# A change to a kernel

A Trainium2 kernel in Tile. Each change is traced through the code before it is run; then its result is given, and at the end why.

## The inputs

From the reference program:

~~~python
D_MODEL = 1024
BATCH = 1
SEQ = 512
DEPTH = 2
GRID_W = 64
CTX_LEN = 256
HEAD_DIM = 64
N_HEADS = D_MODEL // HEAD_DIM
HEADS_A = N_HEADS // 2
HEADS_B = N_HEADS - HEADS_A
GQA_GROUP = 4
KV_A = HEADS_A // GQA_GROUP
KV_B = HEADS_B // GQA_GROUP
WINDOW = 128
Q_BLOCK = 128
HEADS_C = D_MODEL // (2 * HEAD_DIM)
FFN_HIDDEN = ((8 * D_MODEL // 3 + 255) // 256) * 256
ROPE_THETA = 10000.0
EPS = 1e-6
NEG_INF = -1e30
N_EVEN = (DEPTH + 1) // 2
N_ODD = DEPTH // 2
EVEN_IN = (HEADS_A + 2 * KV_A + HEADS_B + 2 * KV_B) * HEAD_DIM
EVEN_OUT = (HEADS_A + HEADS_B) * HEAD_DIM
ODD_IN = 3 * 2 * HEADS_C * HEAD_DIM
ODD_OUT = HEADS_C * 2 * HEAD_DIM
kernel_name = "hybrid_dit_window_axial_diff_prefix"
_drawn_inputs = setup_inputs
def setup_inputs(seed: int = 0) -> dict:
    key = jax.random.key(seed)
    ks = jax.random.split(key, 26)
    f32 = jnp.float32
    def nrm(k, shape, s):
        return jax.random.normal(k, shape, f32) * s
    def gain(k, shape):
        return 1.0 + 0.02 * jax.random.normal(k, shape, f32)
    D, F, d = D_MODEL, FFN_HIDDEN, HEAD_DIM
    return {
        "x": nrm(ks[0], (BATCH, SEQ, D), 1.0),
        "c": nrm(ks[1], (BATCH, D), 1.0),
        "ctx": nrm(ks[2], (BATCH, CTX_LEN, D), 1.0),
        "c_ctx": nrm(ks[3], (D,), 1.0),
        "mod_w": nrm(ks[4], (DEPTH, D, 6 * D), 0.5 * D ** -0.5),
        "mod_b": nrm(ks[5], (DEPTH, 6 * D), 0.02),
        "norm_mix_w": gain(ks[6], (DEPTH, D)),
        "norm_ffn_w": gain(ks[7], (DEPTH, D)),
        "ev_w_in": nrm(ks[8], (N_EVEN, D, EVEN_IN), D ** -0.5),
        "ev_w_out": nrm(ks[9], (N_EVEN, EVEN_OUT, D), EVEN_OUT ** -0.5),
        "ev_qn_a": gain(ks[10], (N_EVEN, d)),
        "ev_kn_a": gain(ks[11], (N_EVEN, d)),
        "ev_qn_b": gain(ks[12], (N_EVEN, d)),
        "ev_kn_b": gain(ks[13], (N_EVEN, d)),
        "ev_sink_a": nrm(ks[14], (N_EVEN, HEADS_A), 0.5),
        "od_w_in": nrm(ks[15], (N_ODD, D, ODD_IN), D ** -0.5),
        "od_w_out": nrm(ks[16], (N_ODD, ODD_OUT, D), ODD_OUT ** -0.5),
        "od_qn": gain(ks[17], (N_ODD, d)),
        "od_kn": gain(ks[18], (N_ODD, d)),
        "od_lq1": nrm(ks[19], (N_ODD, d), 0.1),
        "od_lk1": nrm(ks[20], (N_ODD, d), 0.1),
        "od_lq2": nrm(ks[21], (N_ODD, d), 0.1),
        "od_lk2": nrm(ks[22], (N_ODD, d), 0.1),
        "od_subln": gain(ks[23], (N_ODD, 2 * d)),
        "ffn_w_in": nrm(ks[24], (DEPTH, D, 2 * F), D ** -0.5),
        "ffn_w_out": nrm(ks[25], (DEPTH, F, D), F ** -0.5),
    }
def setup_inputs(seed=0):
    import zlib
    import numpy as np
    out = dict(_drawn_inputs(seed))
    spreads = {}
    factors = {'norm_mix_w': 8.0,
     'norm_ffn_w': 6.625,
     'ev_qn_a': 8.0,
     'ev_kn_a': 8.0,
     'ev_qn_b': 8.0,
     'ev_kn_b': 8.0,
     'ev_sink_a': 8.0,
     'od_qn': 8.0,
     'od_kn': 8.0,
     'od_lq1': 8.0,
     'od_lk1': 8.0,
     'od_lq2': 37.516,
     'od_lk2': 8.0,
     'od_subln': 197.35}
    for name, (base, spread) in spreads.items():
        noise = np.random.default_rng([zlib.crc32(name.encode()), seed]).standard_normal(out[name].shape)
        drawn = base * np.exp(spread * noise) if base else spread * noise
        out[name] = __import__('jax').numpy.asarray(drawn.astype(out[name].dtype))
    for name, factor in factors.items():
        out[name] = (out[name] * factor).astype(out[name].dtype)
    return out
~~~

## The kernel

This version passes the check below. Parts that the changes do not touch are left out, as marked.

~~~python
import math
from contextlib import ExitStack, contextmanager
from itertools import islice
import numpy as np
import concourse.bass as bass
import concourse.tile as tile
from concourse import mybir
from concourse._compat import with_exitstack
F32 = mybir.dt.float32
F32R = mybir.dt.float32r
BF16 = mybir.dt.bfloat16
AF = mybir.ActivationFunctionType
# ... lines 13 to 16 left out
D = 1024
KT = D // P
SEQ = 512
CTX = 256
NT = (SEQ + CTX) // P
# ... lines 22 to 24 left out
FFN = 2816
# ... lines 26 to 30 left out
CTX_FIRST = (4, 5, 0, 1, 2, 3)
# ... lines 32 to 47 left out
def backbone(es: ExitStack, tc: tile.TileContext, x, c, ctx, c_ctx, mod_w, mod_b, norm_mix_w, norm_ffn_w,
# ... lines 49 to 54 left out
    keep = es.enter_context(tc.tile_pool(name="keep", bufs=1))
# ... lines 56 to 59 left out
    turn = {"acc": 0, "tr": 0, "sum": 0}
    def phase_pool(name, side="left", **kw):
        return tc.tile_pool(name=name, bufs=1, side=side, reuse_waits="tile", **kw)
    class Pool:
        def __init__(self, name, side="left", **kw):
            self.cm = phase_pool(name, side, **kw)
            self.pool = self.cm.__enter__()
        def close(self):
            self.cm.__exit__(None, None, None)
    def raw_tile(shape, name):
        return keep.tile(shape, F32, name=name, tag="raw", bufs=2)
    def acc_tile(name, n=512, one=None):
        if one is None:
            one = turn["acc"] = 1 - turn["acc"]
        return p_1.tile([P, 512], F32, name=name, tag=f"acc{one}")[:, :n]
# ... lines 75 to 81 left out
    def behind(*names):
        with ExitStack() as st:
            for name in names:
                if name in turn:
                    st.enter_context(tc.issue_after(turn[name].ins))
            yield
# ... lines 88 to 117 left out
    bcol = cp.tile([P, 2, 6, KT], F32, name="bcol")
    nc.vector.tensor_copy(bcol.rearrange("p l j k -> p (l j k)"), pb)
    s_pad = cp.tile([P, KT, 32], F32, name="s_pad")
# ... lines 121 to 128 left out
    modc = [cp.tile([P, 6, KT, 2], F32, name=f"modc{l}") for l in range(2)]
    aff = [cp.tile([P, 2, KT, 2], F32, name=f"aff{l}") for l in range(2)]
    def mod_steps(l, part, n, new_tile, pool, bank, wide=None, room=("modr", 1)):
        width, pieces = 256, 2
        c0 = part * D + n * width
        ps = p_1.tile([P, width], F32, name="mod", tag=bank) if wide is None else \
            wide.pool.tile([P, 1024], F32, name="mod", tag="sc", bufs=2)[:, :width]
        kp = KT // pieces
        for pc in range(pieces):
            w = new_tile([P, kp, width], "modw")
            nc.sync.dma_start(
                w, mod_w[l, pc * kp * P:(pc + 1) * kp * P, c0:c0 + width].rearrange("(j p) n -> p j n", p=P))
            for a in range(kp):
                k = pc * kp + a
                j = k % 4
                nc.tensor.matmul(ps[32 * j:32 * j + 32, :], s_pad[:, k, :], w[:, a, :],
                                 start=k < 4, stop=k >= 4, tile_position=(0, 32 * j))
        r = pool.tile([P, width], F32, name="modr", tag=room[0], bufs=room[1])
        turn["modr"] = nc.scalar.copy(r, ps)
        yield
        nb = width // P
        k0, k1 = n * nb, (n + 1) * nb
        pc2 = p_1.tile([P, nb, 2], F32, name="modcol", tag=bank)
        for b in range(nb):
            nc.tensor.matmul(pc2[:, b, :], r[:, b * P:(b + 1) * P], sel2, start=True, stop=True)
        add_mod(l, part, k0, k1, pc2, 2)
    def mod_chunk(*args, **kw):
        for _ in mod_steps(*args, **kw):
            pass
    def mod_stream(groups, pool, bank):
# ... lines 159 to 164 left out
        def load(g, c, pc):
            l, part, n, streams = c
            w = pool.tile([P, 4, width], F32, name="modw", tag="mw", bufs=3)
            nc.sync.dma_start(w, mod_w[l, pc * 4 * P:(pc + 1) * 4 * P, part * D + n * width:
                                       part * D + (n + 1) * width].rearrange("(j p) n -> p j n", p=P))
            raws.append((g, c, pc, w))
        def products(g, c, pc, w):
            streams = c[3]
            if not pc:
                accs[c] = [pool.tile([P, width], F32, name="ma", tag="ma", bufs=6) for _ in range(streams)]
            for i, acc in enumerate(accs[c]):
                scale = [cols[:, 8 * i + 4 * pc + k:8 * i + 4 * pc + k + 1] for k in range(4)]
                if i == 0 and (streams == 2 or c[2] % 2 == 0):
                    for k in range(4):
                        if pc or k:
                            nc.vector.scalar_tensor_tensor(acc, w[:, k], scale[k], acc, ALU.mult, ALU.add)
                        else:
                            nc.vector.tensor_scalar(acc, w[:, k], scale[k], None, ALU.mult)
# ... lines 183 to 187 left out
                if pc:
                    nc.gpsimd.tensor_add(pr[:, 0], pr[:, 0], pr[:, 1])
                    nc.gpsimd.tensor_add(acc, acc, pr[:, 0])
                else:
                    nc.gpsimd.tensor_add(acc, pr[:, 0], pr[:, 1])
            if pc and c == g[-1]:
                full.append(g)
        def sums(g):
            every = [acc for c in g for acc in accs.pop(c)]
            m = len(every)
            ps = bank_tile("modrow", [P, width])
            for j, acc in enumerate(every):
                nc.tensor.matmul(ps[32 * j:32 * j + 32, :], cst[:, C_ONE:C_ONE + 32], acc, start=True, stop=True,
# ... lines 201 to 209 left out
            for l, part, n, streams in g:
                add_mod(l, part, 2 * n, 2 * n + 2, ps[:, :, i:i + streams], streams)
                i += streams
        while pieces or raws or full or rows:
            if rows:
                for _ in rows.pop():
                    pass
            if full:
                rows.append(sums(full.pop()))
                next(rows[0])
            if len(raws) == 2 or not pieces and raws:
                with behind("evac"):
# ... lines 222 to 225 left out
    def add_mod(l, part, k0, k1, ps, streams):
        mc = modc[l][:, part, k0:k1, 0:streams]
        nc.vector.tensor_tensor(mc, ps, bc(bcol[:, l, part, k0:k1], 2, streams), ALU.add)
        if part in (1, 4):
            f = 0 if part == 1 else 1
# ... lines 231 to 234 left out
    def gate_mem(l, part, i, bank=None):
        ps = tr_tile("gps", [KT, P]) if bank is None else p_1.tile([KT, P], F32, name="gps", tag=bank)
        nc.tensor.transpose(ps, modc[l][:, part, :, i], ident)
        row = small.tile([KT, P], F32, name="grow", tag="grow", bufs=2)
        nc.vector.tensor_copy(row, ps)
        mem = gmem[l, part, i] = dram.tile([KT, P], F32, name="gmem", tag=f"gmem{l}{part}{i}")
        nc.sync.dma_start(mem, row)
    def gate_row(l, part, i, pool):
        if (l, part, i) not in gmem:
            gate_mem(l, part, i)
        g = pool.tile([P, D], F32, name=f"g{i}", tag=f"g{i}")
        with tc.issue_after(turn["load"].ins):
            nc.sync.dma_start(g, dram_rows(gmem[l, part, i].rearrange("k p -> (k p)")))
        return g
    hT = [[keep.tile([P, KT, SEQ], F32R, name=f"hT{j}", tag=f"hT{j}"), None] for j in range(2)]
    def ctx_room(shape, dtype, name):
        return [keep.tile(shape, dtype, name=f"{name}{j}", tag=f"hTc{j}") for j in range(2)]
    def open_ctx():
        for j, new in enumerate(ctx_room([P, KT, TOK - SEQ], F32R, "hTc")):
# ... lines 254 to 259 left out
    def norm_steps(t, xt, l, f, pool, tags=(("nh", 2), ("nhc", 2)), room=None, bank=tr_tile, to=None, pool_scale=False):
        i = 0 if t < NTX else 1
        h, hc = room or (pool.tile([P, KT, P], F32, name=name, tag=tag, bufs=n)
# ... lines 263 to 273 left out
        for g in range(2):
# ... lines 275 to 277 left out
            ks = slice(4 * g, 4 * g + 4)
            for k in range(4):
                kk = 4 * g + k
                sc, sh = aff[l][:, f, kk, i:i + 1], modc[l][:, 3 * f, kk, i:i + 1]
                if g:
                    nc.scalar.activation(halves[g][:, k], pt[:, k, :], AF.Identity, bias=sh, scale=sc)
                else:
                    nc.vector.tensor_scalar(halves[g][:, k], pt[:, k, :], sc, sh, ALU.mult, ALU.add)
            hi, lo = (to(j, g) if to else tile_T(j, t)[:, ks] for j in range(2))
            turn["hi"] = nc.scalar.copy(hi, halves[g])
            (nc.gpsimd if g and not pool_scale else nc.vector).tensor_sub(lo, halves[g], f32(hi))
    def norm_hT(*args, **kw):
        with tc.high_priority(300):
            for _ in norm_steps(*args, **kw):
                pass
    def unit(pool, views, shape, bufs, name, sub=None, new_tile=raw_tile):
        raw = new_tile(shape, name + "r")
# ... lines 295 to 297 left out
        hi = p_hi.tile(shape, F32R, name=name + "h", tag="whi", bufs=bufs)
        lo = p_lo.tile(shape, F32R, name=name + "l", tag="wlo", bufs=bufs)
        with behind("pool_scale"):
            nc.scalar.copy(hi, raw)
            (sub or nc.vector).tensor_sub(lo, raw, f32(hi))
        return hi, lo
    def load_x(t, back=False):
        xt = keep.tile([P, D], F32, name=f"x{t}", tag="xo", bufs=6)
        src, t0 = (out if back else x, t) if t < NTX else (ctx, t - NTX)
        nc.sync.dma_start(xt, src[0, t0 * P:(t0 + 1) * P, :])
        return xt
    def rope_tables(pool, wq, wk):
        rp = raw_tile([P, NTX, 2, HD], "rp")
        nc.sync.dma_start(rp, rope)
        w = pool.tile([P, 2, HD], F32, name="rw", tag="rw")
        nc.sync.dma_start(w[:, 0, :], dram_rows(wq))
        nc.sync.dma_start(w[:, 1, :], dram_rows(wk))
        nc.vector.tensor_scalar(w[:, 0, :], w[:, 0, :], HD ** -0.5, None, ALU.mult)
        tb = pool.tile([P, 2, NTX, 2, HD], F32, name="rt", tag="rt")
        for j in range(2):
            nc.vector.tensor_tensor(tb[:, j, :, 0, :], rp[:, :, 0, :], bc(w[:, j, :], 1, NTX), ALU.mult)
            sw = swap_pairs(w[:, j, :])
            nc.vector.tensor_tensor(tb[:, j, :, 1, :].rearrange("p t (a b) -> p t a b", b=2),
                                    rp[:, :, 1, :].rearrange("p t (a b) -> p t a b", b=2),
                                    bc(sw, 1, NTX), ALU.mult)
        return w, tb
    def head_tables(pool, wq, wk, nq, nk):
        rp = raw_tile([P, NTX, 2, HD], "rp")
        nc.sync.dma_start(rp, rope)
        n = nq + nk
        w = pool.tile([P, 2, 2, HD], F32, name="rw", tag="rw")
        nc.sync.dma_start(w[:, 0, 0, :], dram_rows(wq))
        nc.sync.dma_start(w[:, 0, 1, :], dram_rows(wk))
        nc.vector.tensor_scalar(w[:, 0, 0, :], w[:, 0, 0, :], HD ** -0.5, None, ALU.mult)
        for j in range(2):
            nc.vector.tensor_copy(w[:, 1, j, :].rearrange("p (a b) -> p a b", b=2), swap_pairs(w[:, 0, j, :]))
        tb = pool.tile([P, NTX, 2, n, HD], F32, name="rt", tag="rt")
        wc = pool.tile([P, n, HD], F32, name="rc", tag="rc")
        for j, h0, m in ((0, 0, nq), (1, nq, nk)):
            nc.vector.tensor_copy(wc[:, h0:h0 + m], bc(w[:, 0, j, :], 1, m))
            for i in range(2):
                wj = bc(bc(w[:, i, j, :], 1, m), 1, NTX)
                nc.vector.tensor_tensor(tb[:, :, i, h0:h0 + m], bc(rp[:, :, i, :], 2, m), wj, ALU.mult)
        return wc, tb
    def rotate_all(raw, h0, n, t, wc, tb, pool):
        sq = pool.tile([P, n * HD], F32, name="sq", tag="qz", bufs=2)
        nc.scalar.activation(sq, raw, AF.Square)
        ss = small.tile([P, n], F32, name="qss", tag="qss")
        nc.vector.tensor_reduce(ss, sq.rearrange("p (h d) -> p h d", d=HD), AX.X, ALU.add)
        r = rsqrt(ss, n, 1.0 / HD, "q")
        y = pool.tile([P, n, HD], F32, name="qy", tag="qy", bufs=2)
        rh = raw.rearrange("p (h d) -> p h d", d=HD)
        if t >= NTX:
            nc.vector.tensor_tensor(y, rh, wc[:, h0:h0 + n], ALU.mult)
            return y, r
        z = pool.tile([P, n, HD], F32, name="qz", tag="qz", bufs=2)
        nc.vector.tensor_tensor(z.rearrange("p h (a b) -> p (h a) b", b=2),
                                swap_pairs(raw), tb[:, t, 1].rearrange("p h (a b) -> p (h a) b", b=2), ALU.mult)
        nc.vector.tensor_tensor(y, rh, tb[:, t, 0], ALU.mult)
        nc.vector.tensor_add(y, y, z)
        return y, r
    def rotate(raw, nq, nk, t, w, tb, pool):
        n = nq + nk
        sq = pool.tile([P, n * HD], F32, name="sq", tag="qz", bufs=2)
        nc.scalar.activation(sq, raw, AF.Square)
        ss = small.tile([P, n], F32, name="qss", tag="qss")
        nc.vector.tensor_reduce(ss, sq.rearrange("p (h d) -> p h d", d=HD), AX.X, ALU.add)
        r = rsqrt(ss, n, 1.0 / HD, "q")
        y = pool.tile([P, n, HD], F32, name="qy", tag="qy", bufs=2)
        rh = raw.rearrange("p (h d) -> p h d", d=HD)
        parts = [p for p in ((0, 0, nq), (1, nq, nk)) if p[2]]
        if t >= NTX:
            for j, h0, m in parts:
                nc.vector.tensor_tensor(y[:, h0:h0 + m], rh[:, h0:h0 + m], bc(w[:, j, :], 1, m), ALU.mult)
            return y, r
        z = pool.tile([P, n, HD], F32, name="qz", tag="qz", bufs=2)
        for j, h0, m in parts:
            sn = tb[:, j, t, 1, :].rearrange("p (a b) -> p a b", b=2)
            nc.vector.tensor_tensor(z[:, h0:h0 + m].rearrange("p h (a b) -> p h a b", b=2),
                                    swap_pairs(rh[:, h0:h0 + m]), bc(sn, 1, m), ALU.mult)
# ... lines 378 to 391 stand in the diff
        eng.tensor_add(xt[:, n * 512:(n + 1) * 512], xt[:, n * 512:(n + 1) * 512], tmp)
    def split(pool, src, shape, tag, bufs):
        hi = pool.tile(shape, F32R, name=tag + "h", tag=tag + "h", bufs=bufs)
        lo = pool.tile(shape, F32R, name=tag + "l", tag=tag + "l", bufs=bufs)
        turn[tag] = nc.scalar.copy(hi, src), nc.vector.tensor_sub(lo, src, f32(hi))
        return hi, lo
    def weights0(b, wp, subs, new_tile=raw_tile, loads=((0, 1), (), (2,), (3,))):
        qc, kc, vc = ((b * 256, 512 + 64 * b, 640 + 64 * b) if b < 2 else
                      (768 + (b - 2) * 256, 1280 + 64 * (b - 2), 1408 + 64 * (b - 2)))
        for u in range(4):
            if not u:
                raws = []
            for v in loads[u]:
                raws.append(new_tile([P, 2, 384], "wir"))
                for c0, c1, s in ((0, 256, qc), (256, 320, kc), (320, 384, vc)):
                    turn["load"] = nc.sync.dma_start(
                        raws[-1][:, :, c0:c1],
                        ev_w_in[0, v * 256:(v + 1) * 256, s:s + c1 - c0].rearrange("(j p) n -> p j n", p=P))
            if not u:
                yield
            raw = raws.pop(0)
            hi, lo = (wp.tile([P, 2, 384], F32R, name=f"wi{z}", tag=f"w{z}", bufs=WBUF + 1) for z in ("hi", "lo"))
            nc.scalar.copy(hi, raw)
            subs[u % len(subs)].tensor_sub(lo, raw, f32(hi))
            yield hi, lo
    def tables0(j, tabs, wp):
        tabs[j] = rope_tables(wp, *((ev_qn_a[0], ev_kn_a[0]) if j == 0 else (ev_qn_b[0], ev_kn_b[0])))
    def in_proj0(b, ws, tabs, wp, st, later, begun={}):
        kT = st.tile([P, 2, TOK], F32R, name="kT", tag="kT")
        vv = st.tile([P, NT, HD], F32, name="vv", tag="vv")
        qs = {}
        yield qs, kT, vv
        for t in CTX_FIRST:
            ps = begun[t] if t in begun else acc_tile("inps", 384, one=int(b == 0 and t == CTX_FIRST[-1]))
            for k in range(0, KT, 2):
                if k:
                    yield
                if t in begun:
                    continue
                project(ps, t, ws, 0, 384, range(k, k + 2))
            raw = wp.tile([P, 384], F32, name="qkv", tag="qkv", bufs=2)
            nc.scalar.copy(raw, ps)
            nc.gpsimd.tensor_copy(vv[:, t, :], raw[:, 320:384])
            y, r = rotate(raw[:, 0:320], 4, 1, t, *tabs[b // 2], wp)
            nc.gpsimd.tensor_tensor(y, y, bc(r, 2, HD), ALU.mult)
            qd = wp.tile([P, 4, 2, HD], F32R, name="qd", tag="qd", bufs=2)
            nc.scalar.copy(qd[:, :, 0, :], y[:, 0:4])
            nc.vector.tensor_sub(qd[:, :, 1, :], y[:, 0:4], f32(qd[:, :, 0, :]))
            kd = wp.tile([P, 2, 2, HD], F32R, name="kd", tag="kd", bufs=2)
            kb = bc(y[:, 4, :], 1, 2)
            nc.scalar.copy(kd[:, 0], kb)
            nc.gpsimd.tensor_sub(kd[:, 1], kb, f32(kd[:, 0]))
            def turn_q(t=t, qd=qd):
                pt = tr_tile("qpt", [P, 4, P], F32R)
                for h in range(4):
                    nc.tensor.transpose(pt[:, h, :], qd[:, h].rearrange("p a d -> p (a d)"), identr)
                qt = st.tile([P, 4, P], F32R, name="qt", tag="qt", bufs=6)
                nc.scalar.copy(qt, f32(pt))
                qs[t] = qt
            def turn_k(t=t, kd=kd):
                pk = tr_tile("kpt", [P, 2, P], F32R)
                for j in range(2):
                    nc.tensor.transpose(pk[:, j, :], kd[:, j].rearrange("p a d -> p (a d)"), identr)
                nc.scalar.copy(kT[:, :, t * P:(t + 1) * P], f32(pk))
            later += [turn_q, turn_k]
            yield
    def attend0(b, t, state, o_t, sink, negsink, mp):
        qs, kT, vv = state
        isA = b < 2
        if t >= NTX:
            xt0, nx = 0, 0
        elif isA:
            xt0 = max(t - 1, 0)
            nx = min(t + 2, NTX) - xt0
        else:
            xt0, nx = 0, NTX
# ... lines 468 to 477 left out
        for hp in range(2):
            nm = small.tile([P, 2], F32, name="nm", tag="nm")
            sm = small.tile([P, 2], F32, name="sm", tag="sm")
            hs = 4 * b + 2 * hp
            for hh in range(2):
                sc = p_sc.pool.tile([P, 1024], F32, name="sc", tag="sc", bufs=2)
                q = qs[t][:, 2 * hp + hh, :]
                for s0, c0, c1, last in ((256, SEQ, TOK, True), (512, k0, k1, not masks))[:2 if nx else 1]:
                    for j in range(2):
                        nc.tensor.matmul(sc[:, s0:s0 + c1 - c0], q, kT[:, j, c0:c1], start=j == 0, stop=bool(j and last))
                for a, (kk, mk) in enumerate(masks):
                    nc.tensor.matmul(sc[:, 512 + kk * P:512 + (kk + 1) * P], identb, maskb[:, mk, :],
                                     start=False, stop=a == len(masks) - 1)
                p = Pt[2 * hp + hh]
                s = sc[:, 256:256 + n]
                c1 = slice(hh, hh + 1)
                if isA:
                    mx = small.tile([P, 1], F32, name="mx", tag="mx")
                    nc.vector.tensor_reduce(mx, s, AX.X, ALU.max)
                    nc.vector.scalar_tensor_tensor(nm[:, c1], mx, -1.0, negsink[:, hs + hh:hs + hh + 1],
                                                   ALU.mult, ALU.min)
                else:
                    nc.vector.tensor_reduce(nm[:, c1], s, AX.X, ALU.max, negate=True)
                turn["exp"] = nc.scalar.activation(p[:, :n], s, AF.Exp, bias=nm[:, c1], accum_out=sm[:, c1])
                if not hh:
                    yield
            if isA:
                es_ = small.tile([P, 2], F32, name="es", tag="es")
                nc.gpsimd.tensor_add(es_, nm, sink[:, hs:hs + 2])
# ... lines 507 to 549 left out
    def weight1(h, u, wh, sub, new_tile=raw_tile):
# ... lines 551 to 555 left out
    class Proj1:
        def __init__(self, h, ws, tabs, wp, st, qp):
            self.h, self.ws, self.wp, self.qp = h, ws, wp, qp
# ... lines 559 to 564 left out
        def sums(self, t, ps, ks):
            project(ps[:, :self.width(t)], t, self.ws, 384 - self.width(t), 384, ks)
        def finish(self, t, ps):
            n, wp, kT, qs = self.width(t), self.wp.pool, self.kT, self.qs
            m, h0 = (n - P) // HD, 0 if t < NTX else 2
            raw = wp.tile([P, 384], F32, name="qkv", tag="qkv", bufs=4)
            nc.scalar.copy(raw[:, :n], ps[:, :n])
            nc.gpsimd.tensor_copy(self.vv[:, t, :], raw[:, n - P:n])
            y, r = rotate_all(raw[:, :n - P], h0, m, t, self.wc, self.tb, wp)
            nc.gpsimd.tensor_tensor(y, y, bc(r, 2, HD), ALU.mult)
            nq = m - 2
            if nq:
                qd = wp.tile([P, 2, 2, 2, HD], F32R, name="qd", tag="qd", bufs=3)
# ... lines 578 to 580 left out
            kd = wp.tile([P, 2, 2, HD], F32R, name="kd", tag="kd", bufs=3)
# ... lines 582 to 597 left out
    def attend1(h, t, state, o_t, nlam, subln, mp):
# ... lines 599 to 602 left out
        for a in range(2):
            sc = p_sc.pool.tile([P, 1024], F32, name="sc", tag="sc", bufs=2)
            for s0, k0, k1 in ((256, SEQ, TOK), (512, 0, SEQ)):
                so = sc[:, s0:s0 + k1 - k0]
                nc.tensor.matmul(so, qs[t][:, 0, a, :], kT[:, a, k0:k1], start=True, stop=False)
                nc.tensor.matmul(so, qs[t][:, 1, a, :], kT[:, a, k0:k1], start=False, stop=True)
            s = sc[:, 256:256 + TOK]
# ... lines 610 to 645 left out
    def out_unit(raw, hi, lo, sub, pieces=1):
# ... lines 647 to 651 left out
    def out_units0(wp):
        def tile(name, dtype):
            return wp.tile([P, D], dtype, name=name, tag="w", bufs=2 * KT)
        raws = [tile("wor", F32) if k < KT - 2 else raw_tile([P, D], "wor") for k in range(KT)]
        for k, raw in enumerate(raws):
            nc.sync.dma_start(raw, ev_w_out[0, k * P:(k + 1) * P, :])
        for raw in raws:
# ... lines 659 to 662 left out
    class OutProj:
        def __init__(self, l, ws, o_t, xs):
            self.l, self.ws, self.o_t, self.xs, self.g = l, ws, o_t, xs, {}
# ... lines 666 to 668 left out
        def operand(self, t, parts=((0, 4), (4, 8)), bank=tr_tile):
# ... lines 670 to 682 left out
            if k1 == KT:
                self.xs[t] = load_x(t, True)
        def term(self, t, n, k, ps):
            hi, lo = tile_T(0, t)[:, k, :], tile_T(1, t)[:, k, :]
            a, b = (z[:, n * 512:(n + 1) * 512] for z in self.ws[k])
            nc.tensor.matmul(ps, hi, a, start=k == 0, stop=False)
            nc.tensor.matmul(ps, hi, b, start=False, stop=False)
            nc.tensor.matmul(ps, lo, a, start=False, stop=k == KT - 1)
        def added(self, t, n, ps, pool=None, add=nc.vector):
            residual(self.xs[t], ps, self.g[0 if t < NTX else 1], n, pool, add, 1)
        def sums(self, t, bank=None, pool=None, add=nc.vector, ns=range(2)):
            for n in ns:
                ps = acc_tile("ops", one=bank)
                for k in range(KT):
                    self.term(t, n, k, ps)
                self.added(t, n, ps, pool, add)
    PRODUCTS = {"P1": ("G1", "B11", 0), "P2": ("G2", "B21", 2), "P3": ("S4", "B22", 1), "P4": ("U2", "T4", 0),
# ... lines 700 to 710 left out
        for th, after in (("1", (last_norm, differences)), ("2", (None, last_difference))):
# ... lines 712 to 714 left out
    def raw_quarters():
        wide = []
        def first_raw(name):
            i = QUARTERS.index(name) % 2
            if not i:
                wide.append(raw_tile([P, 2, 4, P], "wr"))
            return wide[-1][:, i]
        return first_raw
    def gate_up_blocks(l, N, H, order, first_raw, next_raw, ring, ahead, early, tmp, deep, hid, singles, z, after, done=None):
        raw, sums, ops, psum, tmps = {}, {}, {}, {}, {}
# ... lines 725 to 732 left out
        def load(f):
            nonlocal loaded
            while loaded <= min(f, NF - 1):
                for name in QUARTERS:
                    c0 = loaded * P + (FFN if name[0] == "U" else 0)
                    u = int(name[1]) - 1
                    w = raw[loaded, name] = (first_raw if loaded == 0 else next_raw)(name)
                    turn["load"] = nc.sync.dma_start(
                        w, ffn_w_in[l, u * 512:(u + 1) * 512, c0:c0 + P].rearrange("(j p) n -> p j n", p=P))
                loaded += 1
        def source(n):
# ... lines 744 to 752 left out
            else:
                w = tr_tile("ws", [P, 4, P])
# ... lines 755 to 781 left out
        def product(f, p):
            whi, wlo = ops[f, uses(f, p)]
            if p in plain:
                b, th = f"B{p[1:]}", int(p[2]) - 1
                ps = bank(f, (int(p[0] == "U"), th))[:, :N]
                first, final = p[1] == "1", p[1] == "2"
            else:
                _, b, i = PRODUCTS[p]
                ps = bank(f, i)[:, :N]
                first, final = p in ("P1", "P2", "P5"), p in ("P2", "P3", "P4")
            for k in range(4):
                for q, (w, h) in enumerate(((whi, 0), (whi, 1), (wlo, 0))):
                    nc.tensor.matmul(ps, w[:, k, :], H[b][h][:, k, :], start=first and k == 0 and q == 0,
# ... lines 795 to 806 left out
            elif p == "P5":
                copied("s5")
            elif p == "P6":
                copied("s2")
            elif p in ("P2", "P3"):
# ... lines 812 to 815 left out
            elif p == "P7":
                tmps[f, "c2"] = bank(f, 0)[:, N:2 * N] if N <= 256 else small_tile()
                nc.vector.tensor_add(tmps[f, "c2"], ps, tmps[f, "s5"])
            elif p == "P4":
# ... lines 820 to 825 left out
            elif p[:2] == "G2":
                tmps[f, "sg"] = small_tile()
                nc.scalar.activation(tmps[f, "sg"], ps, AF.Silu)
            elif p[:2] == "U2":
# ... lines 830 to 834 left out
        while n < len(QUARTERS) + 2:
            with behind(*((after,) if n >= len(early) else ())):
                operand(n)
            n += 1
        for s in order:
# ... lines 840 to 843 left out
            for _ in range(2 if i > 2 else 0):
# ... lines 845 to 847 left out
                elif n == len(early) + ahead:
# ... lines 849 to 854 left out
    def way_out0(xs, hidm, pool, places, raws, hook, hooks, done):
        held = 2
        g = [gate_row(0, 5, i, pool) for i in range(2)]
        for p, tiles in enumerate(((4, 5, 0), (1, 2, 3))):
# ... lines 859 to 862 left out
            def ready_hid(f):
# ... lines 864 to 866 left out
                wr = raw_tile([P, D], "wdr")
# ... lines 868 to 897 left out
    def way_out1(xs, hidr, pool, places_w, places_h):
# ... lines 899 to 901 left out
        held = 4
        ready = {}
        def ready_hid(f):
            def views(raw):
                yield raw, ffn_w_out[1, f * P:(f + 1) * P, :]
            if f < len(places_w):
                raw = raw_tile([P, D], "wdr")
# ... lines 909 to 923 left out
            nc.tensor.matmul(ps, hl, a, start=False, stop=f == NF - 1, skip_group_check=True)
        g = gate_row(1, 5, 0, pool)
        for f in range(NF - held):
            ready_hid(f)
            for i in range(len(places)):
                sums(f, i)
        for f in range(NF - held, NF):
            ready_hid(f)
        for i, (t, n) in enumerate(places[:-1]):
            for f in range(NF - held, NF):
                sums(f, i)
            residual(xs[t], banks[i], g, n)
            nc.sync.dma_start(out[0, t * P:(t + 1) * P, n * 512:(n + 1) * 512], xs[t][:, n * 512:(n + 1) * 512])
        t, n = places[-1]
        for c in range(2):
            ps, cs = banks[-1][:, c * 256:(c + 1) * 256], slice(n * 512 + c * 256, n * 512 + (c + 1) * 256)
            for f in range(NF - held, NF):
                hh, hl = (z[:, t // 2, t % 2 * P:(t % 2 + 1) * P] for z in ready[f][0])
                a, b = (z[:, 2 * n + c, :] for z in ready[f][1])
                nc.tensor.matmul(ps, hh, a, start=False, stop=False, skip_group_check=True)
                nc.tensor.matmul(ps, hh, b, start=False, stop=False, skip_group_check=True)
                nc.tensor.matmul(ps, hl, a, start=False, stop=f == NF - 1, skip_group_check=True)
            nc.vector.tensor_mul(ps, ps, g[:, cs])
            nc.vector.tensor_add(xs[t][:, cs], xs[t][:, cs], ps)
            nc.sync.dma_start(out[0, t * P:(t + 1) * P, cs], xs[t][:, cs])
    class Pairs:
        def __init__(self):
            self.new = self.last = None
        def push(self, gen):
            self.flush()
            self.new, self.last = gen, self.new
            next(gen)
            if self.last:
                next(self.last)
        def step(self):
            next(self.new)
            self.flush()
        def flush(self):
            for _ in self.last or ():
                pass
            self.last = None
        def end(self):
            self.flush()
            for _ in self.new:
                pass
    class Staggered:
        def __init__(self):
            self.last = ()
        def push(self, gen):
            next(gen)
            self.flush()
            self.last = gen
        def flush(self):
            for _ in self.last:
                pass
            self.last = ()
    def start_tile(shape, name):
        return start.pool.tile(shape, F32, name=name, tag="mw", bufs=6)
    def start_mod(n):
        for part in range(2):
            mod_chunk(0, part, n, start_tile, start.pool, f"acc{part}", p_sc)
    p_sc = Pool("p_sc0", space=PSUM)
    wp = Pool("mw0", "right")
    xs = {t: load_x(t) for t in CTX_FIRST[:2]}
    start_mod(0)
    start_mod(1)
    xs.update({t: load_x(t) for t in CTX_FIRST[2:]})
    xT = start.pool.tile([P, KT, TOK], F32, name="xT")
    for t in CTX_FIRST:
        h = start.pool.tile([P, D], F32, name="nh", tag="nh", bufs=2)
        ss = small.tile([P, 1], F32, name="nss", tag="nss")
        nc.scalar.activation(h, xs[t], AF.Square, accum_out=ss)
        nc.vector.tensor_scalar(h, xs[t], rsqrt(ss, 1, 1.0 / D, "n"), None, ALU.mult)
        for g in range(2):
            pt = tr_tile("npt", [P, 4, P])
            for k in range(4):
# ... lines 1000 to 1006 stand in the diff
            nc.vector.tensor_scalar(xT[:, k, s0:s1], xT[:, k, s0:s1], aff[0][:, 0, k, i:i + 1],
                                    modc[0][:, 0, k, i:i + 1], ALU.mult, ALU.add)
        for s0, s1, ks in ((SEQ, TOK, slice(k - 1, k + 1)), (0, SEQ, slice(k, k + 1))):
            if s0 == 0 or k % 2:
# ... lines 1011 to 1044 stand in the diff
    tables0(0, tabs, wp.pool)
    start.close()
    at = Pool("mix0")
    sink = at.pool.tile([P, 8], F32, name="sink")
    nc.sync.dma_start(sink, dram_rows(ev_sink_a[0]))
    negsink = at.pool.tile([P, 8], F32, name="negsink")
    nc.vector.tensor_scalar(negsink, sink, -1.0, None, ALU.mult)
    odd = Pool("odd0")
    even = Pool("even0")
    due, made = [], 0
    proj = in_proj0(0, ws, tabs, wp.pool, even.pool, due, begun)
    state = next(proj)
    def quarters(n=1):
        nonlocal made
        for _ in range(n):
            made += 1
            while made % 4 == 0 and len(due) > 2:
                due.pop(0)()
            next(proj)
    def turned0():
        if len(due) > 2:
            due.pop(0)()
    def projected(n):
        quarters((n + 1) // 2)
        turned0()
        quarters(n // 2)
    for _ in range(2 * NT):
        quarters(2)
        turned0()
    o_t = [keep.tile([P, KT, P], F32, name=f"o{t}", tag="xo", bufs=6) for t in range(NT)]
    steps = [(b, t) for b in range(4) for t in (CTX_FIRST if b < 3 else range(NT))]
    attend, mod_runs = {}, []
    def scores0(i):
        if i not in attend:
            b, t = steps[i]
            attend[i] = attend0(b, t, state, o_t, sink, negsink, at.pool)
        next(attend[i])
    turned_all = set()
    def transposes0(i):
        if i in attend and i not in turned_all:
            if next(attend[i]):
                turned_all.add(i)
    def values0(i):
        for _ in attend.pop(i, ()):
            pass
    def mod_run(n):
        for _ in range(n):
            if mods:
                mod_runs.append(mod_steps(*mods.pop(0), raw_tile, at.pool, "acc0"))
                next(mod_runs[-1])
    def mod_ends():
        while mod_runs:
            for _ in mod_runs.pop(0):
                pass
    QUARTS = ((((2, 2),) * 6), ((2, 2),) * 6, ((2, 2), (2, 2), (4, 2), (2, 4), (2, 2), (0, 0)))
    RUNS = ((0, 0, 1, 1, 0, 1), (0, 1, 1, 1, 0, 1), (0, 1, 0, 1, 1, 1))
    units = weights0(1, wp.pool, (nc.gpsimd, nc.vector))
    next(units)
    with behind("started"):
        ws = [next(units) for _ in range(2)]
    if True:
        for i, (b, t) in enumerate(steps):
            j = i % NT
            if i == 5:
                manual = tc.manual_schedule(engines={mybir.EngineType.PE})
                manual.__enter__()
            if j == 0 and b < 3:
                ws += units
                proj = in_proj0(b + 1, ws, tabs, wp.pool, (even if b % 2 else odd).pool, due)
                nxt = next(proj)
            if j == 4 and b < 2:
                units = weights0(b + 2, wp.pool, (nc.gpsimd, nc.vector))
                next(units)
            if b < 3:
                n = QUARTS[b][j]
                scores0(i)
# ... lines 1121 to 1127 left out
                if j == 0 and b == 1:
                    tables0(1, tabs, wp.pool)
# ... lines 1130 to 1132 left out
                if j == 4 and b < 2:
                    ws = [next(units) for _ in range(2)]
# ... lines 1135 to 1144 left out
            if t == 0:
# ... lines 1146 to 1156 left out
                wp.close()
                even.close()
                wp = Pool("w0", "right")
                opa = Pool("opa", "right")
                xs = [None] * NT
                units = out_units0(wp.pool)
                ws = [next(units)]
                oproj = OutProj(0, ws, o_t, xs)
# ... lines 1165 to 1167 left out
            if t < 3:
                with behind("exp"):
                    ws += islice(units, 1)
                transposes0(i - 1)
                scores0(i)
                with behind("exp"):
                    ws += islice(units, t - 1)
                transposes0(i - 1)
                scores0(i)
                with behind("exp"):
                    ws += islice(units, 1)
                scores0(i)
            else:
                scores0(i)
                with behind("exp"):
                    ws += units
# ... lines 1184 to 1188 left out
                if t == 4:
                    room = [z[:, 0] for z in ctx_room([P, 1, KT, P], F32, "nroom")]
# ... lines 1191 to 1193 left out
            if t > 3:
                for _ in norm_steps(t - 4, xs[t - 4], 0, 1, None, room=room):
                    pass
# ... lines 1197 to 1215 left out
        with behind("exp"):
            nc.scalar.activation(small.tile([P, 1], F32, name="nss", tag="nss"), neghalf[:, 0:1], AF.Silu)
        norms = {}
        def norm0(t):
            h = wide[:, :D].rearrange("p (k c) -> p k c", c=P)
            c0 = (t if t >= nh_tiles else NT - 1) * P - half
            to = {"to": lambda j, g: b2[g][j][:, :, c0:c0 + P]} if t >= nh_tiles else {}
            norms[t] = norm_steps(t, xs[t], 0, 1, None, room=(h, [z[:, :, c0:c0 + P] for z in rh]),
                                  bank=tr_tile if t < NT - 1 else z_tile, **to)
            with tc.high_priority(300):
                if t < NT - 1:
                    for _ in norms[t]:
                        pass
                else:
                    next(norms[t])
# ... lines 1231 to 1240 left out
    wp.close()
# ... lines 1242 to 1247 left out
    rows4 = [z.rearrange("p k c -> p (k c)") for z in ctx_room([P, KT, TOK - SEQ], F32R, "hTt")]
# ... lines 1249 to 1252 left out
    def last_norm():
        with tc.high_priority(300):
            for _ in norms[NT - 1]:
                pass
# ... lines 1257 to 1286 left out
    groups = [[(l, part, n + a, 2) for a in range(2)] for l, part in parts for n in (0, 2)]
    groups.append([(1, 2, n, 1) for n in range(4)])
    streams = {}
    def mod_hook():
        if not streams:
            streams[0] = mod_stream(groups, mods0[0].pool, lambda: "acc1")
        if next(streams[0], True):
# ... lines 1294 to 1298 left out
    if True:
# ... lines 1300 to 1308 left out
        wlo = Pool("wlo", "right")
        whi = Pool("whi", "right")
# ... lines 1311 to 1313 left out
        def finish_norm(t):
            def call():
                with tc.high_priority(300):
                    for _ in late_norms[t]:
                        pass
            return call
        def done0(t, n):
# ... lines 1321 to 1324 left out
            if t in (4, 5, 0):
                late_norms[t] = norm_steps(t, xs[t], 1, 0, out0.pool, (("nh", 2), ("nhc", 1)))
                with tc.high_priority(300):
                    next(late_norms[t])
# ... lines 1329 to 1331 left out
        turn["pass"] = 0
        streams[1] = mod_stream([[(1, part, n, 1) for n in range(4)] for part in (3, 4, 5)], mods1.pool,
                                lambda: ("acc1", None)[turn["pass"]])
        def mod_hook1(p, f):
            turn["pass"] = p
            if f % 10 < 9 if p == 0 else f > 7:
                next(streams[1], None)
        ws1 = []
        def small_loads():
            with behind("load"):
                ws1.append(lambda_rows(cp))
        def early_weight(u):
# ... lines 1344 to 1346 left out
            return lambda: ws1.append(weight1(0, u, (whi.pool, wlo.pool), nc.gpsimd, room))
# ... lines 1348 to 1355 left out
    wp = Pool("mw1", "right")
    wh = (whi.pool, wlo.pool)
# ... lines 1358 to 1360 left out
    at = Pool("mix1")
    states = [Pool(f"state{i}") for i in range(3)]
    state = []
    late = []
    count = 0
    def new_head(ws):
        h = len(state)
        state.append(Proj1(h, ws, tabs, wp, states[(7 - h) % 3].pool, at.pool))
    def halves():
        for h in range(1, 8):
            new_head([weight1(h, u, wh, nc.gpsimd) for u in range(4)])
            for t in CTX_FIRST:
# ... lines 1373 to 1375 left out
                state[h].sums(t, ps, range(4, KT))
                late.append((count + 5, state[h].finish(t, ps)))
                yield t
    todo = halves()
    def step():
        nonlocal count
        t = next(todo, None)
        count += 1
        return t
    def turned(always=False):
        if late and (always or late[0][0] <= count):
            late.pop(0)[1]()
    def last_norm0(t):
        h, hc = (raw_tile([P, KT, P], "nhc") if t == 2 and i else keep.tile([P, KT, P], F32, name="nh", tag="xo", bufs=6)
                 for i in range(2))
        with tc.high_priority(300):
            for _ in norm_steps(t, xs[t], 1, 0, None, room=(h, hc), pool_scale=True):
                pass
    if True:
        new_head(ws1)
        first = state[0]
        banks = {t: acc_tile("inps") for t in CTX_FIRST[:2]}
        for t in (0, 2):
            two = p_sc.pool.tile([P, 2, 512], F32, name="inps", tag="sc", bufs=2)
            banks.update({t + a: two[:, a, :] for a in range(2)})
        def ready(t):
            late.append((0, first.finish(t, banks[t])))
        for t in CTX_FIRST[:2]:
            first.sums(t, banks[t], range(KT))
            ready(t)
            last_norm0(t - 3)
        first.sums(0, banks[0], range(4))
        last_norm0(3)
        first.sums(0, banks[0], range(4, KT))
        ready(0)
        for u in range(4):
            for t in range(1, NTX):
                first.sums(t, banks[t], range(2 * u, 2 * u + 2))
# ... lines 1414 to 1422 left out
        with behind("load"):
# ... lines 1424 to 1431 left out
        def scores(i):
            h, t = divmod(i, NTX)
            attend[i] = attend1(h, t, state[h], o_t, nlam, subln, at.pool)
            next(attend[i])
        def transposed(i):
            next(attend[i])
        def values(i):
            if i in attend:
                for _ in attend.pop(i):
                    pass
        last = 8 * NTX - 5
        ws, raws = [], []
        def wo(hi, lo, sub=nc.vector, pieces=1):
            with behind("exp"):
                ws.append(out_unit(raws.pop(0), hi, lo, sub, pieces))
        def wo_raw(raw=None):
            raws.append(out_load(len(ws) + len(raws), raw_tile([P, D], "wor") if raw is None else raw))
        for i in range(last - 1):
# ... lines 1450 to 1463 left out
            elif i in (23, 24):
# ... lines 1465 to 1467 left out
            elif i == 25:
                opa, oproj = None, OutProj(1, ws, o_t, xs)
                wo(*(keep.tile([P, D], F32R, name="wo", tag="xo", bufs=6) for _ in range(2)), nc.gpsimd, 4)
# ... lines 1471 to 1473 left out
        def part(*ks):
            if ks[0] == 0:
                part.ps = acc_tile("ops", one=0)
            for k in ks:
                oproj.term(0, 0, k, part.ps)
            if ks[-1] == KT - 1:
                oproj.added(0, 0, part.ps, opa.pool, nc.gpsimd)
        def acc1(name, shape):
            return acc_tile(name, one=1).rearrange("p (k c) -> p k c", c=P)
        def wo1():
            wo(*(wp.pool.tile([P, D], F32R, name="wo", tag="wo", bufs=10) for _ in range(2)),
               *((nc.gpsimd, 4) if len(ws) in (3, 4, 6) else (nc.vector, 1)))
# ... lines 1486 to 1488 left out
        part(0)
        while late:
            turned(True)
        values(last - 2)
        wp.close()
        wt.close()
        whi.close()
        wlo.close()
        states[2].close()
        wp = Pool("w1", "right")
        for _ in range(3):
            wo_raw(wp.pool.tile([P, D], F32, name="wor", tag="wor", bufs=3))
# ... lines 1501 to 1505 left out
        part(1, 2)
# ... lines 1507 to 1511 left out
        part(3)
# ... lines 1513 to 1517 left out
        part(4)
# ... lines 1519 to 1522 left out
        part(5)
# ... lines 1524 to 1526 left out
        part(6)
        oproj.operand(0, ((7, 8),), acc1)
        two = p_sc.pool.tile([P, 2, 512], F32, name="ops", tag="sc", bufs=2)
# ... lines 1530 to 1533 left out
        part(7)
# ... lines 1535 to 1537 left out
        for k in range(6, KT):
# ... lines 1539 to 1548 left out
        def slot(name, pool, shape=(P, 4, SEQ), dtype=F32):
            return pool.pool.tile(list(shape), dtype, name=name, tag="hid", bufs=3)
        with behind("exp"):
            nc.scalar.activation(small.tile([P, 1], F32, name="nss", tag="nss"), neghalf[:, 0:1], AF.Silu)
        rh = [slot(f"rawh{kh}", low) for kh in range(2)]
        first = [slot("first0", low, (P, 4, 4, P), F32R)]
        def normed(t, stop=None):
            if t not in norms:
                nh = opa.pool.tile([P, KT, P], F32, name="nh", tag="nh", bufs=2) if t < 3 else \
                    keep.tile([P, KT, P], F32, name="nh", tag="hTc0")
                norms[t] = norm_steps(t, xs[t], 1, 1, None, room=(nh, [z[:, :, t * P:(t + 1) * P] for z in rh]),
                                      bank=tr_tile if t < 3 else z_tile)
            with tc.high_priority(300):
                if stop:
                    next(norms[t])
                else:
                    for _ in norms[t]:
                        pass
# ... lines 1567 to 1578 left out
    wp.close()
# ... lines 1580 to 1582 left out
    first.append(slot("first1", high, (P, 4, 4, P), F32R))
# ... lines 1584 to 1590 left out
    tc2 = ctx_room([P, KT, TOK - SEQ], F32R, "hTt")
# ... lines 1592 to 1613 left out
    early = [(z[:, 2 * j], z[:, 2 * j + 1]) for z in first for j in range(2)]
# ... lines 1615 to 1626 left out
    manual.__exit__(None, None, None)
# ... lines 1628 to 1680 left out
~~~

## The check

Each version is built for the chip and then run in the instruction-level simulator with its race detector on. The run must end, and the outputs must be finite and agree with the reference within bounds. A version can fail by a data race, a semaphore race, a deadlock, NaN or inf, wrong values, a read of memory that it has not written, or a refusal by the build. The simulator fills memory that was never written with NaN and refuses most reads of bytes that still belong to an earlier tile. Tile gives a tile its slot at its first write; tiles of one tag take their slots in the order in which the code first writes them, while other ready work may be reordered; a deadlock over slots is found when the kernel is built.

## Change 1, to the kernel above

~~~diff
--- before.py
+++ after.py
@@ -378,14 +378,12 @@
             nc.vector.tensor_tensor(y[:, h0:h0 + m], rh[:, h0:h0 + m], bc(tb[:, j, t, 0, :], 1, m), ALU.mult)
         nc.vector.tensor_add(y, y, z)
         return y, r
-    def project(ps, t, ws, c0, c1, ks=range(KT)):
+    def project(ps, t, ws, c0, c1, ks=range(KT), terms=((0, 0), (0, 1), (1, 0))):
         hs = [tile_T(j, t) for j in range(2)]
         for k in ks:
-            whi, wlo = ws[k // 2]
-            a, b = whi[:, k % 2, c0:c1], wlo[:, k % 2, c0:c1]
-            nc.tensor.matmul(ps, hs[0][:, k, :], a, start=k == 0, stop=False)
-            nc.tensor.matmul(ps, hs[0][:, k, :], b, start=False, stop=False)
-            nc.tensor.matmul(ps, hs[1][:, k, :], a, start=False, stop=k == KT - 1)
+            for j, z in terms:
+                nc.tensor.matmul(ps, hs[j][:, k, :], ws[k // 2][z][:, k % 2, c0:c1], start=(k, j, z) == (0, 0, 0),
+                                 stop=(k, j, z) == (KT - 1, 1, 0))
     def residual(xt, ps, g, n, pool=None, eng=nc.vector, rb=2):
         tmp = ps if pool is None else pool.tile([P, 512], F32, name="rtmp", tag="rtmp", bufs=rb)
         nc.vector.tensor_mul(tmp, ps, g[:, n * 512:(n + 1) * 512])
@@ -1000,7 +998,12 @@
                 nc.tensor.transpose(pt[:, k, :], h[:, (4 * g + k) * P:(4 * g + k + 1) * P], ident)
             nc.scalar.copy(xT[:, 4 * g:4 * g + 4, t * P:(t + 1) * P], pt)
     start_mod(2)
-    units = weights0(0, wp.pool, (nc.vector,), start_tile, ((0, 1, 2), (), (), (3,)))
+    late = [mod_steps(0, part, 3, (raw_tile, start_tile)[part], start.pool, f"acc{part}") for part in range(2)]
+    manual = tc.manual_schedule(engines={mybir.EngineType.PE})
+    manual.__enter__()
+    for g in late:
+        next(g)
+    units = weights0(0, wp.pool, (nc.vector,), start_tile, ((0, 1, 2, 3), (), (), ()))
     next(units)
     def modulated(k):
         for i, (s0, s1) in ((1, (SEQ, TOK)), (0, (0, SEQ))):
@@ -1011,34 +1014,28 @@
                 hi, lo = (cols_T(j, s0, s1)[:, ks, :] for j in range(2))
                 turn["started"] = nc.scalar.copy(hi, xT[:, ks, s0:s1])
                 (nc.gpsimd if s0 else nc.vector).tensor_sub(lo, xT[:, ks, s0:s1], f32(hi))
-    ws, begun = [], {}
+    ws, begun, first = [], {}, CTX_FIRST[:4]
     for k in range(6):
         modulated(k)
         if k % 2:
-            with behind("modr"):
-                ws += islice(units, 1)
-    late = [mod_steps(0, part, 3, (raw_tile, start_tile)[part], start.pool, f"acc{part}") for part in range(2)]
-    manual = tc.manual_schedule(engines={mybir.EngineType.PE})
-    manual.__enter__()
+            ws += islice(units, 1)
     for i in range(0, 4, 2):
         sc = p_sc.pool.tile([P, 1024], F32, name="inps", tag="sc", bufs=2)
-        begun[CTX_FIRST[i]], begun[CTX_FIRST[i + 1]] = sc[:, :384], sc[:, 512:896]
-    for k in range(0, 6, 2):
-        for t in CTX_FIRST[:4]:
-            project(begun[t], t, ws, 0, 384, range(k, k + 2))
-            if (k, t) == (4, CTX_FIRST[0]):
-                for g in late:
-                    next(g)
-            elif (k, t) == (4, CTX_FIRST[1]):
-                for g in late:
-                    for _ in g:
-                        pass
+        begun[first[i]], begun[first[i + 1]] = sc[:, :384], sc[:, 512:896]
+    for t in first:
+        project(begun[t], t, ws, 0, 384, range(2), ((0, 0), (1, 0)))
+        if t == first[0]:
+            for g in late:
+                for _ in g:
+                    pass
+    for t in first:
+        project(begun[t], t, ws, 0, 384, range(2), ((0, 1),))
     for k in range(6, KT):
         modulated(k)
-    with behind("started"):
-        ws += units
-    for t in CTX_FIRST[:4]:
-        project(begun[t], t, ws, 0, 384, range(6, KT))
+    ws += units
+    for k in range(2, KT, 2):
+        for t in first:
+            project(begun[t], t, ws, 0, 384, range(k, k + 2))
     manual.__exit__(None, None, None)
     mods = [(0, part, n) for part in (2, 3, 4) for n in range(4)]
     tabs = {}
~~~

### Trace

1. The hunks in order.
(a) `project` gains `terms`; it indexes `ws[k // 2][z]` and derives `start`/`stop` from `(k, j, z)`.
(b) The two `late` generators are created before `weights0`. The PE manual schedule opens there, and both `next(g)` run at once (tags `raw`, `mw`, `acc0`, `acc1`, `modr`).
(c) `weights0` loads all four raws in its first step (tag `mw`, 6 slots).
(d) `first` names `CTX_FIRST[:4]`; the `behind("modr")` and `behind("started")` wrappers go.
(e) The begun projections now run k 0-1 with terms (0,0),(1,0), finish `late` after the first tile, then run term (0,1), then k 2-7 by pairs after `modulated(6)` and `modulated(7)`.

2. Hunk (a), default terms. For k=0 the sequence is (0,0) with start true, (0,1), (1,0). For k=3 no flag is set. For k=7, (1,0) has stop true. In operands, `hs[0]·ws[..][0]`, `hs[0]·ws[..][1]` and `hs[1]·ws[..][0]` are hi·whi, hi·wlo and lo·whi, in the removed order. `weights0` yields the tuple `hi, lo`. `unit` returns `hi, lo`. The `weight1` body is left out, but the old code unpacked each entry once per k, twice per entry, so an entry was no one-shot generator; a pair type that cannot be indexed would be unusual. `in_proj0` and `Proj1.sums` keep their meaning.

3. Hunk (e), flags over the split calls, for t=4. Call one: k=0 (0,0) start, k=0 (1,0), k=1 (0,0), k=1 (1,0). Call two: (0,1) for k=0 and 1, no start. Then k=2..7, three terms each, stop at k=7 (1,0). That is 4+2+18=24 products, equal to 8×3, none doubled. Could another start clear the partial sum? The Trainium skill's PSUM page says `first_mm` clears the bits of the whole 2 KiB bank over the written quadrants. `sc[:, :384]` covers bytes 0-1535 and `sc[:, 512:896]` bytes 2048-3583 of a two-bank tile, so the four tiles of `first` own four banks. The `late` matmuls write `acc0`/`acc1` in `p_1`, in other live tiles. No start hits an open group.

4. Are the weights present when indexed? The loop takes one unit at k=1, 3 and 5, so `ws` has three entries; call one and call two touch only `ws[0]`. `ws += units` adds the fourth before `range(2, KT, 2)`, which reaches `ws[3]`. With `loads=((0,1,2,3),(),(),())` the `raws` list is filled v=0,1,2,3, and `pop(0)` gives unit u the rows of v=u. The right rows reach each unit.

5. Ring `mw`, 6 slots. `start_mod` 0, 1 and 2 write 4 tiles each (12), late part 1 writes tiles 13 and 14, and the units 15 to 18. Tile 13 reuses the slot of an early tile whose readers are `start_mod(1)` matmuls; tile 15 reuses a slot of `start_mod(2)`; no tile of 9 to 14 waits on a later one. Late part 1's matmuls run at the head of the manual PE order and need no unit. The four units' `[P, 2, 384]` raws take 3072 bytes against 4096 for `modw`, so the slot size stays. Late part 0 takes two `raw` slots for its two pieces, read by the same early matmuls. The DMA order on sync is late, then units, which agrees with the slot order.

6. Ring `modr`, one slot. Late 0 writes r0; late 1 writes r1 into the same slot, yet the `sel2` matmuls that read r0 are written later, after `project(begun[first[0]])`. Does this close a cycle? PE order: late 0 products, late 1 products, four products for tile 4, late 0 column matmuls, late 1 column matmuls. The ACT copy of r1 waits for late 0's column matmuls. Those wait behind the tile 4 products, which need ACT copies: unit 0's hi and `modulated(1)`'s hi. On ACT's strict FIFO a cycle would form only if the r1 copy were placed ahead of those. The manual schedule names only PE, and a slot-blocked copy lets other ready work pass that nothing ties behind it; tiles of the same tag must keep order. Unit and `modulated` copies use other tags. Is anything explicitly tying them behind r1? The old `behind("modr")` would have ordered unit copies after `turn["modr"]`, now the r1 copy, making exactly that cycle. It is removed. `behind("started")` around the fourth unit is removed too. The cycle stays open.

7. Banks `acc0` and `acc1`. Late 0's `ps` waits for `start_mod(2)` part 0's `modcol` to be read by `add_mod`, which depends only on earlier PE work. Its own `modcol` waits for the r0 copy, which is free of later work. Late 1's `modcol` waits for the r1 copy, which waits for late 0's column matmuls, just ahead of it on PE. This drains in order. The `sc` tiles of `begun` wait for `start_mod(2)`'s wide tiles, read by its own `modr` copies, all upstream of the late ones.

8. Modulation data. `start_mod(0..2)` fill k 0-5. Late has n=3, so `k0, k1 = 6, 8`, and parts 0 and 1 fill shift and scale. The generators finish inside `t == first[0]`, before `for k in range(6, KT)` traces `modulated(6)` and its reads of `aff` and `modc`. The dependency is a normal traced write then read. Call one and two need `modulated(0)` and `modulated(1)` only, whose rows are already there.

9. Removed order edges. The wrappers gave only NoSync ordering; data waits come from tile accesses. `turn["started"]` is still set in `modulated`, so the later `behind("started")` has an instruction to follow. `turn["load"]` is still set by the unit loads.

10. Names and space. `first` is rebound later by `first = state[0]` and by the `slot` list, each before its own use; `late` becomes `[]` later as before. The whi/wlo ring must already hold four units, because tiles 2 and 3 of `CTX_FIRST[4:]` read all four after the fourth is made. No new tile tag or size appears.

11. Legality. Matmul operands are the same F32R tiles with the same slices; output is PSUM, 384 columns. Column-tiled `mod_steps` matmuls keep their positions. No engine changes for any instruction.

12. Forecast. The riskiest new access is the r1 copy into the single `modr` slot ahead of the `modulated` copies in written order. It is closed by `manual_schedule(engines={mybir.EngineType.PE})` leaving ACT free, together with the removal of `behind("modr")`. Values are the same 24 products in a new sum order, within fp32 rounding. A build-time deadlock is the residual risk; passing is the expected result.

Verdict before the run: it passes the check (chance of passing: 86 in 100).

### Result

The version passed the check.

## Why change 1 passed

A near version deadlocked:

~~~text
DeadlockException: Deadlock detected!
Tile rw_1918 (needed by I-1919, InstDMACopy from kernel.py::313) is waiting for a slot of tag 'rw' (without tag= or offset=, a tile's tag is its name) of pool 'mw0' (bufs=1); all of that tag's slots are held by rw_578.
Tile modr_394 (needed by I-395, InstTensorCopy from kernel.py::147) is waiting for a slot of tag 'modr' (without tag= or offset=, a tile's tag is its name) of pool 'start' (bufs=1); all of that tag's slots are held by modr_379.
Tile wir_862 (needed by I-863, InstDMACopy from kernel.py::405) is waiting for a slot of tag 'raw' of pool 'keep' (bufs=2); all of that tag's slots are held by wir_846, wir_850.
[cut]
~~~

From that version to this one:

~~~diff
--- before.py
+++ after.py
@@ -1019,6 +1019,5 @@
         modulated(k)
         if k % 2:
-            with behind("modr"):
-                ws += islice(units, 1)
+            ws += islice(units, 1)
     for i in range(0, 4, 2):
         sc = p_sc.pool.tile([P, 1024], F32, name="inps", tag="sc", bufs=2)
@@ -1034,6 +1033,5 @@
     for k in range(6, KT):
         modulated(k)
-    with behind("modr"):
-        ws += units
+    ws += units
     for k in range(2, KT, 2):
         for t in first:
~~~

The pass rests on the single `modr` slot of pool `start`. Both `next(g)` calls now precede the weights, so late part 0's copy fills that slot. Part 1's `nc.scalar.copy(r, ps)` must wait for part 0's `sel2` matmuls. In the manual PE order those stand after `project(begun[first[0]], ...)`, which needs `ws[0]`, and so the scalar copy in `weights0` that makes `hi`.

In this version `ws += islice(units, 1)` stands bare. That copy has another tag and no edge to part 1's copy, so it can run first, the projection proceeds, and the slot is freed.

The near version kept `with behind("modr"):` around it. `turn["modr"]` then held part 1's copy, so the edge closed a ring: weight copy, part 1's copy, `modr` slot, part 0's column matmuls, projection, weight copy. The message says `modr_394` waits on the slot held by `modr_379`; that these are parts 1 and 0 is likely from the order. The waits on `rw` and `raw` are likely consequences.

The earlier kernel had the wrapper too, but drew `next(g)` later, so `turn["modr"]` was then `start_mod(2)`'s copy. The deciding rule comes from the code and the settled rules of `issue_after` and tile slots: an edge behind a blocked copy must not lead back to what frees its slot.

The trace in hindsight. The forecast was right, and step 6 decided it. It traced the `modr` slot through the tile 4 products to unit 0's `hi` copy, and named the removed `behind("modr")` as "making exactly that cycle", which the near version's message, read with the lines that differ, bears out.

Steps 2 and 10 leaned on left-out lines: the `weight1` body for indexable pairs, and the value of `WBUF` for four live weight units. Step 7 leaned on the unprinted buffer count of the `acc` banks. The result settles all three for this build, together with the residual deadlock doubt of step 12. The chip was not run.

To carry over. When a generator that records an instruction in `turn` is drawn earlier, find which instruction each later `behind` now names, and check that whatever frees that instruction's slot does not need the work inside the block, above all under a manual PE order.
